# A change to a kernel

A Trainium2 kernel in raw Bass. Each change is traced through the code before it is run; then its result is given, and at the end why.

## The inputs

From the reference program:

~~~python
D_MODEL = 1024
BATCH = 1
SEQ = 2048
DEPTH = 1
DEC_BATCH = 8
DEC_SEQ = 4
PAST_LEN = 16384
PAGE_SIZE = 128
MIX_W = D_MODEL
MLSTM_W = MIX_W // 2
NH_M = 4
DV = MLSTM_W // NH_M
DK = DV // 2
CONV_CH = MIX_W - MLSTM_W
CONV_W = 3
D_FF = ((8 * D_MODEL + 3 * 256 - 1) // (3 * 256)) * 256
PLE_DIM = 256
CHUNK = 64
GATE_CAP = 15.0
EPS = 1e-6
PROJ_W = 2 * NH_M * DK + MLSTM_W + 2 * NH_M + MLSTM_W + 3 * CONV_CH
kernel_name = "hymba_mlstm_shortconv_decode_step"
_drawn_inputs = setup_inputs
def setup_inputs(seed: int = 0) -> dict:
    key = jax.random.key(seed)
    ks = jax.random.split(key, 24)
    nrm = jax.random.normal
    f32 = jnp.float32
    d = {}
    d["x_prompt"] = nrm(ks[0], (BATCH, SEQ, D_MODEL), f32)
    d["x_sample"] = nrm(ks[1], (DEC_BATCH, DEC_SEQ, D_MODEL), f32)
    d["p_prompt"] = nrm(ks[2], (DEPTH, BATCH, SEQ, PLE_DIM), f32)
    d["p_sample"] = nrm(ks[3], (DEPTH, DEC_BATCH, DEC_SEQ, PLE_DIM), f32)
    d["state_C"] = 0.5 * nrm(ks[4], (DEPTH, DEC_BATCH, NH_M, DK, DV), f32)
    d["state_n"] = 0.5 * nrm(ks[5], (DEPTH, DEC_BATCH, NH_M, DK), f32)
    d["state_m"] = 1.0 + 0.5 * nrm(ks[6], (DEPTH, DEC_BATCH, NH_M), f32)
    d["state_conv"] = nrm(ks[7], (DEPTH, DEC_BATCH, CONV_W - 1, CONV_CH), f32)
    d["g_mix"] = 1.0 + 0.02 * nrm(ks[8], (DEPTH, D_MODEL), f32)
    d["w_in"] = nrm(ks[9], (DEPTH, D_MODEL, PROJ_W), f32) * D_MODEL ** -0.5
    d["b_ig"] = 0.1 * nrm(ks[10], (DEPTH, NH_M), f32)
    d["b_fg"] = 3.0 + 0.1 * nrm(ks[11], (DEPTH, NH_M), f32)
    d["g_mh"] = 1.0 + 0.02 * nrm(ks[12], (DEPTH, MLSTM_W), f32)
    d["conv_w"] = nrm(ks[13], (DEPTH, CONV_W, CONV_CH), f32) * CONV_W ** -0.5
    d["w_out"] = nrm(ks[14], (DEPTH, MIX_W, D_MODEL), f32) * MIX_W ** -0.5
    d["g_ffn"] = 1.0 + 0.02 * nrm(ks[15], (DEPTH, D_MODEL), f32)
    d["w_gate"] = nrm(ks[16], (DEPTH, D_MODEL, D_FF), f32) * D_MODEL ** -0.5
    d["w_up"] = nrm(ks[17], (DEPTH, D_MODEL, D_FF), f32) * D_MODEL ** -0.5
    d["w_down"] = nrm(ks[18], (DEPTH, D_FF, D_MODEL), f32) * D_FF ** -0.5
    d["w_ple"] = nrm(ks[19], (DEPTH, PLE_DIM, D_MODEL), f32) * PLE_DIM ** -0.5
    d["g_ple"] = 1.0 + 0.02 * nrm(ks[20], (DEPTH, D_MODEL), f32)
    d["w_pg"] = nrm(ks[21], (DEPTH, D_MODEL, D_MODEL), f32) * D_MODEL ** -0.5
    d["g_final"] = 1.0 + 0.02 * nrm(ks[22], (D_MODEL,), f32)
    return d
def setup_inputs(seed=0):
    import zlib
    import numpy as np
    out = dict(_drawn_inputs(seed))
    spreads = {}
    factors = {'g_mh': 8.0, 'g_ffn': 5.001, 'g_ple': 7.965, 'g_final': 2.823}
    for name, (base, spread) in spreads.items():
        noise = np.random.default_rng([zlib.crc32(name.encode()), seed]).standard_normal(out[name].shape)
        drawn = base * np.exp(spread * noise) if base else spread * noise
        out[name] = __import__('jax').numpy.asarray(drawn.astype(out[name].dtype))
    for name, factor in factors.items():
        out[name] = (out[name] * factor).astype(out[name].dtype)
    return out
~~~

## The kernel

This version passes the check below. Parts that the changes do not touch are left out, as marked.

~~~python
from contextlib import ExitStack, nullcontext
import concourse.bass as bass
from concourse import mybir
ALU = mybir.AluOpType
ACT = mybir.ActivationFunctionType
F32 = mybir.dt.float32
F32R = mybir.dt.float32r
BF16 = mybir.dt.bfloat16
ds = bass.ds
P = 128
D = 1024
KC = D // P
NH, DK, DV = 4, 64, 128
# ... lines 14 to 18 left out
EPS = 1e-6
NB_S, NT_S = 8, 4
TS = NB_S * NT_S
TP = 1024
TM = TP + TS
NCH = TP // P
# ... lines 25 to 29 left out
COL_G, COL_O = 2 * NH * DK + NH * DV, 2 * NH * DK + NH * DV + 2 * NH
# ... lines 31 to 36 stand in the diff
        self.n = n
        self.sample = n == 1
        self.T = TM if self.sample else TP
        self.nb = 3 if self.sample else 2
        size = self.T // self.nb
        self.blocks = [(b * size, size) for b in range(self.nb)]
        self.tiles = NCH + self.sample
# ... lines 44 to 47 left out
    def take(self, b):
        self.n[b] += 1
        return self.n[b]
    def skip(self, uses, times=1):
        for b, m in uses.items():
            self.n[b] += m * times
# ... lines 54 to 56 left out
    def take(self, b):
        self.k[b] += 1
        return self.base[b] + self.k[b] + self.i * self.uses[b]
class Chain:
    def __init__(self, eng, sem):
        self.eng, self.sem, self.n, self.i, self.per, self.start = eng, sem, 0, 0, 0, 0
    def loop(self, i, per):
        self.i, self.per, self.start = i, per, self.n
# ... lines 65 to 67 left out
    def link(self, ins):
        self.n += 1
        ins.then_inc(self.sem, 1)
        self.eng.wait_ge(self.sem, self.n + self.i * self.per)
def build(nc, x_prompt, x_sample, p_prompt, p_sample, state_C, state_n, state_m, state_conv, g_mix, w_in,
# ... lines 73 to 75 left out
    supers = [Super(0), Super(1)]
    stored_x = [nc.dram_tensor(f"stored_x{n}", (P, KC, TM), F32, kind="Internal").ap() for n in range(2)]
    SLOT = TM * 4
    origin = (nc.sbuf_base + 31) // 32 * 32
    def at(name, shape, dt, offset):
        return nc.alloc_sbuf_tensor_at(name, shape, dt, offset=offset)
# ... lines 82 to 85 left out
    R0 = origin + 32 * SLOT
# ... lines 87 to 93 left out
        q.X, q.U, q.home = x_, u_, home
    G, LF, B, M, R1, W, CS, EM = (rows[:, n, :] for n in range(8))
# ... lines 96 to 98 left out
    kwb = at("kwb", [TS, NH, NB_S, DK], F32, R0)
    stage0 = R0 + 5 * SLOT
    kst = at("kst", [P, PAIRS, P], F32, stage0)
# ... lines 102 to 108 stand in the diff
    slab_at = R0 + 8 * SLOT
    wraw = [at(f"wraw{p}", [P, SLAB], F32, slab_at + p * 4096) for p in range(2)]
    whi = [at(f"whi{p}", [P, SLAB], F32R, slab_at + (2 + p) * 4096) for p in range(2)]
    wlo = [at(f"wlo{p}", [P, SLAB], F32R, slab_at + (4 + p) * 4096) for p in range(2)]
    cursor = [slab_at + 6 * 4096]
    def keep(name, shape, dt=F32):
        size = 1
        for n in shape[1:]:
            size *= n
        size *= 2 if dt == BF16 else 4
        t = at(name, shape, dt, cursor[0])
# ... lines 120 to 125 stand in the diff
    batch_s = keep("batch_s", [P, NB_S])
    state = keep("state", [P, PAIRS, DV + 1])
    ones = keep("ones", [P, 1])
    epst = keep("epst", [P, 1])
    neg_half = keep("neg_half", [P, NCH + 1])
    gmix, gffn, gple, gfin = (keep(n, [P, KC]) for n in ("gmix", "gffn", "gple", "gfin"))
# ... lines 132 to 147 left out
    ss4, dm, d2, tt, rr = (sm[:, n, :] for n in range(5))
# ... lines 149 to 154 stand in the diff
    expE = keep("expE", [P, NH, P])
# ... lines 156 to 162 left out
    ss = keep("ss", [P, TM])
# ... lines 164 to 177 left out
    with ExitStack() as ctx:
        bank = [ctx.enter_context(nc.psum_tensor(f"bank{b}", [P, 512], F32)) for b in range(8)]
# ... lines 180 to 187 left out
        full = [sem(f"full{b}") for b in range(8)]
        free = [sem(f"free{b}") for b in range(8)]
        dve_own, pool_own = sem("dve_own"), sem("pool_own")
# ... lines 191 to 197 stand in the diff
        x_in = [sem(f"x_in{t}") for t in range(NCH)]
# ... lines 199 to 222 left out
            return eng.Fori(first, last) if last - first > 1 else nullcontext(first)
# ... lines 224 to 234 stand in the diff
            lf_fills(banks, q)
# ... lines 236 to 255 left out
        def _(sp):
# ... lines 257 to 282 left out
            for q in supers:
                X, v, s0 = q.X, S[q.n], q.slab0
                par = s0 % 2
                if q.n == 0:
                    banks.skip(TILE_USES, NCH)
                    was_read(sp, banks, 2, 3)
                    sp.dma_start(stored_x[0][:, :, 0:q.T], q.home[:, :, 0:q.T]).then_inc(v["x_stored"], 16)
                    for p in range(2):
                        sp.dma_start(xs[p][:, :], x_prompt[0, TP + p * P:TP + (p + 1) * P, :])\
# ... lines 292 to 298 stand in the diff
                            src = x_prompt[0, ds(i * 2 * P + (TP + (2 + p) * P), P), :]
                            sp.wait_ge(free[3], tile0 + 2 * i + p + 2)
# ... lines 301 to 307 left out
                if q.n == 0:
                    sp.wait_ge(free[3], tile0 + NCH)
# ... lines 310 to 377 left out
                for g in range(4):
# ... lines 379 to 390 stand in the diff
                    sp.wait_ge(S[1]["x_stored"], 16 * supers[1].tiles)
# ... lines 392 to 412 left out
        def _(pe):
# ... lines 414 to 416 left out
            def product(q, no, bk, p, kc, n, b, src=(AH, AL), begins=False, ready=None):
                b0, bl = q.blocks[b]
                pe.wait_ge(free[bk], no)
# ... lines 420 to 430 left out
                    last = nc.tensor.matmul(o, lo[:, k, cols_], mh, start=False, stop=k == kc - 1)
# ... lines 432 to 442 stand in the diff
                pe.wait_ge(v["staged"], c + 1)
                pe.wait_ge(free[2], f.exponent)
# ... lines 445 to 451 stand in the diff
                    last = nc.tensor.matmul(bank[3][0:n, h * n:(h + 1) * n], kst[:, h // 2, 0:n], qz[:, h, 0:n],
# ... lines 453 to 514 left out
            def to_tokens(f, src, t, bk0, n=P):
                for m in range(2):
                    pe.wait_ge(free[bk0 + m], f.take(bk0 + m))
                    for c in range(4):
# ... lines 519 to 533 stand in the diff
                uses = {0: nb, 1: nb}
                if q.n == 0:
                    for t in range(NCH):
                        pe.wait_ge(x_in[t], 16)
# ... lines 538 to 544 stand in the diff
                            ready=lambda b, k: pe.wait_ge(v["low"], KC * b + k + 1))
# ... lines 546 to 554 stand in the diff
                    pe.wait_ge(free[5], columns)
                    for r, row in enumerate((CS, LF, EM)):
                        for t in range(q.tiles):
# ... lines 558 to 563 left out
                    for j in range(PAIRS):
                        for b0, bl in q.blocks:
                            bk, no = pairs[k]
                            pe.wait_ge(free[bk], no)
# ... lines 568 to 656 left out
                def embedding_tokens():
# ... lines 658 to 668 left out
                    if q.sample:
                        pe.wait_ge(free[6], banks.take(6))
                        for c in range(2):
                            last = nc.tensor.transpose(bank[6][:, c * TS:(c + 1) * TS], pst_s[0:TS, c * P:(c + 1) * P],
                                                       ident[0:TS, 0:TS])
                        last.then_inc(full[6], 1)
                s = s0 + 25
# ... lines 676 to 683 stand in the diff
                    slab_ready(s)
                    for n in range(4):
                        for b in range(nb):
# ... lines 687 to 692 stand in the diff
                def up_chunk(f, s, p, first):
# ... lines 694 to 720 left out
                for size, before in ((4, 16), (2, 20)):
                    for c in range(size):
# ... lines 723 to 736 stand in the diff
                assert s == s0 + SLABS
            for t in range(q.tiles):
# ... lines 739 to 742 left out
        def _(act):
            banks = Banks()
            act.sem_inc(hi_done, 2)
            act.wait_ge(consts_made, 1)
            def next_high(s, i=0, step=0):
                p = s % 2
# ... lines 749 to 759 stand in the diff
                src = next_x[:, c, b0:b0 + bl] if normed == "normed" and q.n else tmp[m % 3][:, 0:bl]
                nc.scalar.activation(AH[:, c, b0:b0 + bl], src, ACT.Copy).then_inc(v[high], 1)
            def chunk_exps(v, n0, c, p, n=P):
# ... lines 763 to 766 left out
                for h in range(NH):
                    last = nc.scalar.activation(expE[0:n, h, 0:n], bank[2][0:n, h * n:(h + 1) * n], ACT.Exp,
                                                bias=colst[p][0:n, h:h + 1])
# ... lines 770 to 774 left out
            def chunk_squares(v, n0, c, n=P):
                f = ChunkFills(n0, c)
                act.wait_ge(free[3], f.score + 1)
                for bk, no, hs in ((4, f.out01, (0, 1)), (5, f.out23, (2, 3))):
                    act.wait_ge(full[bk], no)
                    for h in hs:
                        o = (h % 2) * (DV + 1)
                        last = nc.scalar.activation(expE[0:n, h, :], bank[bk][0:n, o:o + DV], ACT.Square,
                                                    scale=DV ** -0.5, accum_out=ss4[0:n, h:h + 1])
                last.then_inc(v["sq_done"], 1)
            def chunk_out(n0, c, tok, n=P):
                act.wait_ge(full[7], ChunkFills(n0, c).h_t)
                for h in range(NH):
                    last = nc.scalar.activation(X[:, 4 + h, tok], bank[7][:, h * n:(h + 1) * n], ACT.Copy,
                                                scale=gmh[:, h:h + 1])
                last.then_inc(free[7], 1)
            for q in supers:
                X, U, v, s0, nb = q.X, q.U, S[q.n], q.slab0, q.nb
# ... lines 793 to 811 left out
                else:
                    act.wait_ge(S[0]["x4"], supers[0].nb * (KC + 1))
                    act.wait_ge(v["low"], KC * nb)
                    nc.scalar.activation(y_stage[:, :, :], U[:, :, 0:P], ACT.Copy).then_inc(S[0]["y_staged"], 1)
                next_high(s0 + 1)
                for b in range(nb):
# ... lines 818 to 825 stand in the diff
                act.wait_ge(v["lf_abs"], nb + 1)
                nc.scalar.activation(EM[0:NH, 0:q.T], EM[0:NH, 0:q.T], ACT.Ln, bias=1.0).then_inc(v["lf_soft"], 1)
                def next_tile(f, i, p, n=P):
# ... lines 829 to 834 left out
                    tok = ds(t * P, P) if n == P else slice(TP, TM)
# ... lines 836 to 844 left out
                def finished_tile(f, i, p, stage_next):
# ... lines 846 to 858 left out
                    for m in range(2):
                        nc.scalar.activation(y_rows[:, m * 512:(m + 1) * 512], bank[2 + m][:, :], ACT.Copy,
                                             scale=y_roots[:, 0, 0:1]).then_inc(free[2 + m], 1)
# ... lines 862 to 894 left out
                def mixer_turn(i, sample=False):
                    f = Fills(banks, i, loop_uses)
                    k = nb % 2
                    for n in range(4):
# ... lines 899 to 906 left out
                        for b0, bl in q.blocks:
                            no = f.take(k % 2)
# ... lines 909 to 953 left out
                for first, last in ((0, 2), (2, 4)):
                    with act.Fori(first, last) as i:
                        f = Fills(banks, i, uses)
                        k = 0
                        for p in range(2):
                            next_high(s + p + 1, i, 2)
                            for b0, bl in q.blocks:
                                act.wait_ge(free[k % 2], f.take(k % 2) + 1)
                                act.wait_ge(v["res_sum"], k + 1 + 2 * nb * i)
                                nc.scalar.activation(tmp[k % 2][:, 0:bl], X[:, 2 * i + p, b0:b0 + bl], ACT.Square)\
                                    .then_inc(v["res_sq"], 1)
                                k += 1
                    if last == 2:
# ... lines 967 to 981 stand in the diff
# ... lines 982 to 985 left out
                    for b, (b0, bl) in enumerate(q.blocks):
                        act.wait_ge(free[3 + b], f.take(3 + b) + 1)
                        nc.scalar.activation(hid[:, 0, hc, b0:b0 + bl], sl[:, b0:b0 + bl], ACT.Copy).then_inc(v["h_hi"], 1)
# ... lines 989 to 993 left out
                with act.Fori(0, 4) as g:
# ... lines 995 to 998 left out
                    for n in range(4):
                        next_high(s + 9 + n, g, 12)
                        if n >= 2:
                            for b0, bl in q.blocks:
                                act.wait_ge(v["e_sum"], k + 1 + 2 * nb * g)
                                nc.scalar.activation(tmp[k % 2][:, 0:bl], U[:, 2 * g + n - 2, b0:b0 + bl], ACT.Square)\
                                    .then_inc(v["e_sq"], 1)
# ... lines 1006 to 1009 left out
                for size in (4, 2):
                    for c in range(size):
                        up_chunk(banks, s, 0, c, count)
# ... lines 1013 to 1019 stand in the diff
                        for n in range(KC // size * nb):
                            no = banks.take(6 + k % 2)
                            if size == 2:
                                c, (b0, bl) = k // nb, q.blocks[k % nb]
                                act.wait_ge(free[6 + k % 2], no + 1)
                                nc.scalar.activation(AH[:, c, b0:b0 + bl], X[:, c, b0:b0 + bl], ACT.Copy).then_inc(v["x3_hi"], 1)
                            k += 1
                        s += 1
                def gate_block(no, i, k, b):
                    b0, bl = q.blocks[b]
                    act.wait_ge(full[k % 2], no)
# ... lines 1031 to 1062 left out
        def _(dve):
# ... lines 1064 to 1126 left out
            for q in supers:
                X, U, v, s0, nb = q.X, q.U, S[q.n], q.slab0, q.nb
                T = q.T
# ... lines 1130 to 1149 left out
                for b in range(nb):
                    dve.sem_inc(free[5 + b], 1)
# ... lines 1152 to 1154 left out
                for b, (b0, bl) in enumerate(q.blocks):
                    dve.wait_ge(full[b % 2], banks.take(b % 2))
                    nc.vector.tensor_scalar(G[0:2 * NH, b0:b0 + bl], bank[b % 2][0:2 * NH, 0:bl], bias8[:, 0:1], None,
                                            ALU.add).then_inc(free[b % 2], 1)
                lf = lf_fills(banks, q)
                own.link(nc.vector.tensor_copy(pair_rows[:, :, :].rearrange("p j (hh d) -> p (j hh) d", hh=2),
                                               ident[0:NH, 0:NH].unsqueeze(2).to_broadcast([NH, NH, DK])))
                own.link(nc.vector.memset(W[0:NH, 0:T], 1.0))
                own.link(nc.vector.memset(W[0:NH, 0:TP:P], 0.0))
                if q.sample:
# ... lines 1165 to 1174 stand in the diff
                own.link(nc.vector.tensor_tensor_scan(M[0:NH, 0:TP], LF[0:NH, 0:TP], G[0:NH, 0:TP], carry[:, 0:1],
                                                      ALU.add, ALU.max))
# ... lines 1177 to 1193 left out
                for a, z, n, m0 in spans:
# ... lines 1195 to 1197 left out
                    own.link(nc.vector.tensor_tensor(W[0:NH, a:z].rearrange("p (c n) -> p c n", **by), r1,
                                                     mprev[:, m0:m0 + k].unsqueeze(2).to_broadcast([NH, k, n]), ALU.add))
                    end = R1[0:NH, a + n - 1:z:n].unsqueeze(2).to_broadcast([NH, k, n])
# ... lines 1201 to 1206 stand in the diff
                if q.sample:
# ... lines 1208 to 1210 left out
                for j in range(PAIRS):
                    for b0, bl in q.blocks:
                        bk, no = pairs[k]
                        dve.wait_ge(full[bk], no)
                        nc.vector.scalar_tensor_tensor(qw[:, j, b0:b0 + bl], X[:, j, b0:b0 + bl], QSCALE,
                                                       bank[bk][:, 0:bl], ALU.mult, ALU.mult).then_inc(free[bk], 1)
# ... lines 1217 to 1233 left out
                def mixer_turn(i, sample=False):
# ... lines 1235 to 1244 left out
                    for b, (b0, bl) in enumerate(q.blocks):
                        dve.wait_ge(free[turns[nb + b][0]], turns[nb + b][1] + 1)
                        bk, no = turns[2 * nb + b]
# ... lines 1248 to 1250 left out
                    for b in range(2):
                        bk, no = turns[2 * nb + nb - 1 - b]
# ... lines 1253 to 1274 left out
                    for b, (b0, bl) in enumerate(q.blocks):
                        bk, no = turns[3 * nb + b]
# ... lines 1277 to 1324 left out
                def embedding_low():
# ... lines 1326 to 1338 left out
                    if q.sample:
                        banks.take(6)
                        dve.wait_ge(v["p_hi"], NCH // 2 + 1)
                        nc.vector.tensor_tensor(hid[:, 1, 0:2, TP:TM], bank[6][:, 0:2 * TS].rearrange("p (c n) -> p c n", c=2),
                                                hid[:, 0, 0:2, TP:TM], ALU.subtract).then_inc(free[6], 1)
                for first, last in ((0, 2), (2, 4)):
                    dve.wait_ge(v[f"reload{first // 2}"], 16)
                    with dve.Fori(first, last) as i:
                        f = Fills(banks, i, uses)
                        k = 0
                        for p in range(2):
                            for b0, bl in q.blocks:
                                dve.wait_ge(full[k % 2], f.take(k % 2))
                                x = X[:, 2 * i + p, b0:b0 + bl]
                                nc.vector.tensor_tensor(x, x, bank[k % 2][:, 0:bl], ALU.add).then_inc(free[k % 2], 1)
                                k += 1
# ... lines 1355 to 1366 stand in the diff
                        dve.wait_ge(free[b], f.take(b) + 1)
                        dve.wait_ge(full[3 + b], f.take(3 + b))
                        nc.vector.tensor_tensor(sl[:, b0:b0 + bl], sl[:, b0:b0 + bl], bank[3 + b][:, 0:bl], ALU.mult)\
                            .then_inc(free[3 + b], 1)
                    for b, (b0, bl) in enumerate(q.blocks):
                        dve.wait_ge(v["h_hi"], count + b + 1)
                        nc.vector.tensor_tensor(hid[:, 1, hc, b0:b0 + bl], sl[:, b0:b0 + bl], hid[:, 0, hc, b0:b0 + bl],
                                                ALU.subtract).then_inc(v["h_lo"], 1)
                def down(f, low_too):
                    for k in range(KC * nb):
                        c, (b0, bl) = k // nb, q.blocks[k % nb]
                        no = f.take(6 + k % 2)
                        dve.wait_ge(full[6 + k % 2], no)
# ... lines 1380 to 1385 left out
                def final_low(k):
                    c, (b0, bl) = k // nb, q.blocks[k % nb]
                    dve.wait_ge(v["x3_hi"], k + 1)
                    nc.vector.tensor_tensor(AL[:, c, b0:b0 + bl], X[:, c, b0:b0 + bl], AH[:, c, b0:b0 + bl],
                                            ALU.subtract).then_inc(v["x3_lo"], 1)
# ... lines 1391 to 1400 left out
                for size in (4, 2):
                    for c in range(size):
# ... lines 1403 to 1417 stand in the diff
                    g_, x = sl[:, b0:b0 + bl], X[:, 2 * i + k // nb, b0:b0 + bl]
                    own.link(nc.vector.tensor_tensor(g_, g_, U[:, 2 * i + k // nb, b0:b0 + bl], ALU.mult))
                    nc.vector.tensor_tensor(x, x, g_, ALU.add).then_inc(v["x4"], 1)
# ... lines 1421 to 1463 left out
        def _(pool):
            banks = Banks()
            pool.sem_inc(lo_done, 2)
            for v in S:
                for name in ("res_sum", "e_sum"):
                    pool.sem_inc(v[name], 1)
            pool.sem_inc(S[1]["x_kept"], 1)
            made = Chain(pool, pool_own)
# ... lines 1472 to 1474 left out
            made.link(nc.gpsimd.memset(sm[:, :, :], 0.0))
            def select(t, pattern, base, cm, op, fill):
                made.link(nc.gpsimd.affine_select(out=t, in_=t, compare_op=op, fill=fill, base=base, pattern=pattern,
# ... lines 1478 to 1483 stand in the diff
            select(batch_s[:, :], [[-NT_S, NB_S]], 0, 1, ALU.is_ge, 0.0)
            select(batch_s[:, :], [[NT_S, NB_S]], NT_S - 1, -1, ALU.is_ge, 0.0)
            pool.sem_inc(consts_made, 1)
            def next_low(s, i=0, step=0):
                p = s % 2
                pool.wait_ge(hi_done, s + 3 + step * i)
                nc.gpsimd.tensor_tensor(wlo[p][:, :], wraw[p][:, :], whi[p][:, :], ALU.subtract).then_inc(lo_done, 1)
            def clear_sums(v, q, name):
                nc.gpsimd.memset(ss[:, 0:q.T], 0.0).then_inc(v[name], 1)
# ... lines 1493 to 1505 left out
            for q in supers:
                X, U, v, s0, nb = q.X, q.U, S[q.n], q.slab0, q.nb
# ... lines 1508 to 1544 left out
                qkv_part(PARTS[0])
# ... lines 1546 to 1553 stand in the diff
                for b, k in qkv_uses(q).items():
# ... lines 1555 to 1558 left out
                def stage_scores(c, tok, n=P):
                    pool.wait_ge(full[7], n0[7] + 2 * c - 1)
                    stage_keys(tok, n)
                    made.link(nc.gpsimd.tensor_copy(vst[:, :, 0:n], X[:, 4:8, tok]))
                def stage_keys(tok, n=P):
                    made.link(nc.gpsimd.tensor_copy(kst[:, :, 0:n], X[:, 2:4, tok]))
# ... lines 1565 to 1571 stand in the diff
                        r = slice(half * DK, (half + 1) * DK)
                        made.link(nc.gpsimd.tensor_copy(qwz[r, half:NH:2, 0:n], qw[r, :, tok]))
                    made.link(nc.gpsimd.tensor_copy(colst[p][0:n, 0:12].rearrange("p (r h) -> p r h", r=3), cols[0:n, :, c, :]))
                    nc.gpsimd.tensor_copy(colst[p][:, 12:14], decay[:, :, c if n == P else 0]).then_inc(v["staged"], 1)
                def root(c, n=P):
                    pool.wait_ge(v["root_in"], c + 1)
                    nc.gpsimd.tensor_tensor(rr[0:n, :], tt[0:n, :], neg_half[0:n, 0:NH], ALU.pow).then_inc(v["root_done"], 1)
# ... lines 1579 to 1597 left out
                def stage_sample():
# ... lines 1599 to 1604 left out
                    for half in range(2):
# ... lines 1606 to 1609 left out
                        pool.sem_inc(batch_queries, 1)
# ... lines 1611 to 1617 left out
                banks.skip(qkv_uses(q), 4)
# ... lines 1619 to 1625 stand in the diff
                chunk(3, 0)
# ... lines 1627 to 1635 left out
                if q.sample:
# ... lines 1637 to 1642 stand in the diff
                        next_low(s + p + 1, i, 2)
# ... lines 1644 to 1649 stand in the diff
                pool.wait_ge(v["low2"], KC * nb)
                clear_sums(v, q, "e_sum")
                with pool.Fori(0, 4) as g:
                    for n in range(12):
                        next_low(s + n + 1, g, 12)
                        if n >= 10:
                            for b in range(nb):
                                add_square(v, q, "e_sum", "e_sq", (n - 10) * nb + b, b, 2 * nb * g)
                s += 48
# ... lines 1659 to 1664 stand in the diff
                    roots_of_x(S[1]["x_root"], 0, NCH)
# ... lines 1666 to 1672 left out
                for g in range(4):
# ... lines 1674 to 1680 stand in the diff
                if q.n == 0:
                    banks.skip({5 + b: 1 for b in range(supers[1].nb)})
# ... lines 1683 to 1714 left out
~~~

## The check

Each version is built for the chip and then run in the instruction-level simulator with its race detector on. The run must end, and the outputs must be finite and agree with the reference within bounds. A version can fail by a data race, a semaphore race, a deadlock, NaN or inf, wrong values, a read of memory that it has not written, or a refusal by the build. The simulator fills memory that was never written with NaN and refuses most reads of bytes that still belong to an earlier tile. The race detector takes semaphore waits and drains, with what follows from them, as order. Queue order serves between TensorE's matmuls and transposes, except in the row-tile case below; on another engine it does not order a compute instruction's write after an earlier compute instruction's read, whatever the distance. It also counts as data races, when nothing orders them, two engines on one PSUM bank and 32-partition quadrant, reads included; two matmuls from different row tiles of one tiling mode into one bank and quadrant; and two Pool instructions in which different Q7 cores both read or both write the same 16 partitions, the cores being counted from each operand's start partition. A wait on an engine's compute instruction covers its earlier compute instructions. Most reads of SBUF or PSUM bytes last written under another tensor's name are refused, padding included.

## Change 1, to the kernel above

~~~diff
--- before.py
+++ after.py
@@ -31,6 +31,7 @@
 COL_B = COL_O + NH * DV
 COL_C = COL_B + 512
 COL_H = COL_C + 512
+HI = 32
 N_CONSTS = 2 + 4 + 3 + 1 + 8
 class Super:
     def __init__(self, n):
@@ -102,7 +103,9 @@
     qz = at("qz", [P, NH, P], F32, stage0 + 1024)
     qwz = at("qwz", [P, NH, P], F32, stage0 + 3072)
     vst = at("vst", [P, NH, P], F32, stage0 + 5120)
-    rz = at("rz", [P, P], F32, stage0 + 7168)
+    rz = at("rz", [P, P], F32R, stage0 + 7168)
+    R1_parts = at("R1_parts", [P, TM], F32R, R0 + 4 * SLOT)
+    R1_high = at("R1_high", [P, TM], F32R, R0 + 2 * SLOT)
     cv = at("cv", [P, TM], F32, R0 + 7 * SLOT)
     qb = at("qb", [P, NH, NB_S, TS], F32, R0 + 4 * SLOT)
     pst = at("pst", [P, NCH, PLE], F32, R0 + 6 * SLOT)
@@ -120,6 +123,7 @@
         cursor[0] += (size + 31) // 32 * 32
         return t
     ident = keep("ident", [P, P])
+    pick = keep("pick", [P, NH], F32R)
     identb = keep("identb", [P, P], BF16)
     causal = keep("causal", [P, P], BF16)
     causal_s = keep("causal_s", [P, NB_S, NT_S], BF16)
@@ -149,6 +153,8 @@
     sq_tile = keep("sq_tile", [P, 2])
     x_sums = keep("x_sums", [P, NCH + 1])
     x_roots = keep("x_roots", [P, NCH + 1])
+    means = keep("means", [P, NCH + 1])
+    mean_roots = keep("mean_roots", [P, NCH + 1])
     y_sums = keep("y_sums", [P, 3, 2])
     y_roots = keep("y_roots", [P, 3, 2])
     mix0 = cursor[0]
@@ -191,7 +197,7 @@
         names = ["x_landed0", "x_landed1", "x_sq", "x_kept", "x_root", "x_stored", "x_back", "normed", "high", "low",
                  "softcap", "lf_abs", "lf_soft", "rows_made", "rows_exp", "stage_clear", "staged", "conv_done",
                  "sq_done", "root_in", "root_done", "sig_o", "merged", "mix_hi", "mix_lo", "reload0", "reload1", "p_landed",
-                 "p_hi", "res_sq", "res_sum", "normed2", "high2", "low2", "e_sq", "e_sum", "e_done",
+                 "p_hi", "res_sq", "res_sum", "res_mean", "res_root", "e_mean", "e_root", "normed2", "high2", "low2", "e_sq", "e_sum", "e_done",
                  "h_hi", "h_lo", "x3_hi", "x3_lo", "x4", "gain_in", "y_staged", "y_sq", "y_root", "y_gained",
                  "y_out0", "y_out1", "y_out2"]
         S = [{n: sem(f"{n}_{q}") for n in names} for q in range(2)]
@@ -224,11 +230,16 @@
         def qkv_uses(q):
             return {0: q.nb, 1: q.nb, 2: 2, 3: 2}
         def lf_fills(banks, q):
-            return [banks.take(2 + b) for b in range(q.nb)]
+            return [banks.take(5 + b) for b in range(q.nb)]
         def prep_fills(banks, q):
             columns = banks.take(5)
             pairs = [(6 + k % 2, banks.take(6 + k % 2)) for k in range(PAIRS * q.nb)]
             return columns, pairs, banks.take(4)
+        def norm_fills(banks, q):
+            return banks.take(4), [(5 + b, banks.take(5 + b)) for b in range(q.nb)]
+        def embedding_fills(banks, q):
+            return banks.take(7), [(6 + b % 2, banks.take(6 + b % 2)) for b in range(q.nb)]
+        E_BLOCKS = {1: (0, 1), 2: (2,)}
         def qkv_skip(banks, q):
             for b in range(q.nb):
                 banks.take(b % 2)
@@ -292,7 +303,7 @@
                             .then_inc(S[1][f"x_landed{p}"], 16)
                     banks.skip({5 + b: 1 for b in range(q.nb)})
                 slab(s0 + 2, par, w_in_v[:, :, P:2 * P])
-                tile0 = banks.n[3] + 1
+                tile0 = banks.n[3]
                 with sp.Fori(0, 3) as i:
                     for p in range(2):
                         if q.n == 0:
@@ -379,12 +390,14 @@
                     banks.take(2 + g)
                 if q.sample:
                     banks.take(6)
-                banks.skip({0: 4 * q.nb, 1: 4 * q.nb, 6: q.nb})
+                banks.skip({0: 4 * q.nb, 1: 4 * q.nb})
+                norm_fills(banks, q)
                 banks.skip({0: 4 * q.nb, 1: 4 * q.nb})
                 for b in range(q.nb):
                     banks.skip({b: FF, 3 + b: FF})
-                banks.skip({6: 6 * 4 * q.nb + q.nb, 7: 6 * 4 * q.nb})
-                sp.wait_ge(v["e_done"], KC)
+                embedding_fills(banks, q)
+                banks.skip({6: 6 * 4 * q.nb, 7: 6 * 4 * q.nb})
+                sp.wait_ge(v["e_done"], KC * q.nb)
                 sp.dma_start(gain_row[:, :], g_final.rearrange("(a d) -> a d", a=1).to_broadcast([P, D])).then_inc(v["gain_in"], 16)
                 if q.n == 0:
                     was_filled(sp, banks, 6, 7)
@@ -432,11 +445,13 @@
                 last.then_inc(full[bk], 1)
             def slab_ready(s):
                 pe.wait_ge(lo_done, s + 3)
-            def sum_over_features(q, bk=6):
-                for b0, bl in q.blocks:
-                    pe.wait_ge(free[bk], banks.take(bk))
-                    nc.tensor.matmul(bank[bk][:, 0:bl], ones[:, 0:1].to_broadcast([P, P]), ss[:, b0:b0 + bl],
-                                     start=True, stop=True).then_inc(full[bk], 1)
+            def column_sums(q, fill, bk):
+                pe.wait_ge(free[bk], fill)
+                for t in range(q.tiles):
+                    n = P if t < NCH else TS
+                    last = nc.tensor.matmul(bank[bk][0:n, t:t + 1], ss[:, t * P:t * P + n], ones[:, 0:1],
+                                            start=True, stop=True)
+                last.then_inc(full[bk], 1)
             def chunk_scores(v, n0, c, n=P):
                 f = ChunkFills(n0, c)
                 mask = causal[:, :] if n == P else causal_s[:, :, :].rearrange("p b t -> p (b t)")
@@ -445,7 +460,7 @@
                 for h in range(NH):
                     e = bank[2][0:n, h * n:(h + 1) * n]
                     nc.tensor.matmul(e, identb[:, 0:n], mask, start=True, stop=False)
-                    last = nc.tensor.matmul(e, ident[:, h:h + 1].to_broadcast([P, n]), rz[:, 0:n], start=False, stop=True)
+                    last = nc.tensor.matmul(e, pick[:, h:h + 1].to_broadcast([P, n]), rz[:, 0:n], start=False, stop=True)
                 last.then_inc(full[2], 1)
                 pe.wait_ge(free[3], f.score)
                 for h in range(NH):
@@ -519,15 +534,15 @@
                         last = nc.tensor.transpose(bank[bk0 + m][0:n, c * P:(c + 1) * P],
                                                    src[:, m * 4 + c, t * P:t * P + n], ident[:, :])
                     last.then_inc(full[bk0 + m], 1)
-            def spread_roots(q, b, no):
+            def spread_roots(q, b, bk, no, roots):
                 b0, bl = q.blocks[b]
-                pe.wait_ge(free[5 + b], no)
+                pe.wait_ge(free[bk], no)
                 for t in range(b0 // P, (b0 + bl - 1) // P + 1):
                     a, z = max(b0, t * P), min(b0 + bl, (t + 1) * P)
                     n = P if t < NCH else TS
-                    last = nc.tensor.matmul(bank[5 + b][:, a - b0:z - b0], x_roots[0:n, t:t + 1].to_broadcast([n, P]),
+                    last = nc.tensor.matmul(bank[bk][:, a - b0:z - b0], roots[0:n, t:t + 1].to_broadcast([n, P]),
                                             ident[0:n, a - t * P:z - t * P], start=True, stop=True)
-                last.then_inc(full[5 + b], 1)
+                last.then_inc(full[bk], 1)
             for q in supers:
                 X, U, v, s0, nb = q.X, q.U, S[q.n], q.slab0, q.nb
                 par = s0 % 2
@@ -538,7 +553,7 @@
                         to_features(banks, xin[t])
                         if t % 4 == 3:
                             pe.wait_ge(v["x_root"], t // 4 + 1)
-                            spread_roots(q, t // 4, banks.take(5 + t // 4))
+                            spread_roots(q, t // 4, 5 + t // 4, banks.take(5 + t // 4), x_roots)
                 slab_ready(s0)
                 for b in range(nb):
                     product(q, banks.take(b % 2), b % 2, par, KC, 0, b, begins=b == 0,
@@ -546,9 +561,9 @@
                 was_read(pe, banks, 0, 1)
                 for b, no in enumerate(lf_fills(banks, q)):
                     b0, bl = q.blocks[b]
-                    pe.wait_ge(free[2 + b], no)
-                    nc.tensor.matmul(bank[2 + b][0:NH, 0:bl], ident[0:2 * NH, NH:2 * NH], G[0:2 * NH, b0:b0 + bl],
-                                     start=True, stop=True).then_inc(full[2 + b], 1)
+                    pe.wait_ge(free[5 + b], no)
+                    nc.tensor.matmul(bank[5 + b][0:NH, 0:bl], ident[0:2 * NH, NH:2 * NH], G[0:2 * NH, b0:b0 + bl],
+                                     start=True, stop=True).then_inc(full[5 + b], 1)
                 def gate_rows():
                     columns, pairs, over_chunk = prep_fills(banks, q)
                     pe.wait_ge(v["rows_exp"], 3)
@@ -676,8 +691,6 @@
                 linear(q, s, uses, lambda b, k: pe.wait_ge(v["mix_lo"], KC * b + k + 1), middle=embedding_tokens,
                        first_block=(lambda: chunk_transposes(v, n0, NCH, TS)) if q.sample else None)
                 s += 8
-                pe.wait_ge(v["res_sum"], KC * nb + 2)
-                sum_over_features(q)
                 was_read(pe, banks, 2, 3, 4, 5, 6)
                 k = 0
                 for p in range(2):
@@ -687,6 +700,14 @@
                             product(q, banks.take(k % 2), k % 2, s % 2, 2, n, b, (hid[:, 0], hid[:, 1]),
                                     begins=n == 0 and b == 0)
                             k += 1
+                        if p == 0 and n == 0:
+                            columns, spread = norm_fills(banks, q)
+                            pe.wait_ge(v["res_sum"], KC * nb + 2)
+                            column_sums(q, columns, 4)
+                        if p == 0 and n == 1:
+                            pe.wait_ge(v["res_root"], q.tiles - NCH + 1)
+                            for b in range(nb):
+                                spread_roots(q, b, *spread[b], mean_roots)
                     s += 1
                 def normed_ready(b, k):
                     pe.wait_ge(v["low2"], KC * b + k + 1)
@@ -723,14 +744,19 @@
                         up_chunk(banks, s, s % 2, False)
                         s += 2
                         if size == 4 and c == 0:
+                            columns, spread = embedding_fills(banks, q)
                             pe.wait_ge(v["e_sum"], KC * nb + 2)
-                            sum_over_features(q)
+                            column_sums(q, columns, 7)
+                        if size == 4 and c in E_BLOCKS:
+                            pe.wait_ge(v["e_root"], q.tiles - NCH + 1)
+                            for b in E_BLOCKS[c][:nb - E_BLOCKS[c][0]]:
+                                spread_roots(q, b, *spread[b], mean_roots)
                     down(banks, s, s % 2, size, before)
                     s += size
                 def next_roots():
                     pe.wait_ge(S[1]["x_root"], 2)
                     for b in range(supers[1].nb):
-                        spread_roots(supers[1], b, banks.take(5 + b))
+                        spread_roots(supers[1], b, 5 + b, banks.take(5 + b), x_roots)
                 linear(q, s, uses, lambda b, k: pe.wait_ge(v["x3_lo"], k * nb + b + 1),
                        middle=next_roots if q.n == 0 else None)
                 s += 8
@@ -749,11 +775,6 @@
                 act.wait_ge(landed[p], 16 * (s // 2 + 1) + 8 * step * i)
                 act.wait_ge(slab_begun, s + 1 + step * i)
                 nc.scalar.activation(whi[p][:, :], wraw[p][:, :], ACT.Copy).then_inc(hi_done, 1)
-            def roots(q, bk=6):
-                for b0, bl in q.blocks:
-                    act.wait_ge(full[bk], banks.take(bk))
-                    nc.scalar.activation(ss[:, b0:b0 + bl], bank[bk][:, 0:bl], ACT.Sqrt, bias=epst[:, 0:1],
-                                         scale=1.0 / D).then_inc(free[bk], 1)
             def high_of_normed(v, q, m, normed, high):
                 c, (b0, bl) = m % KC, q.blocks[m // KC]
                 act.wait_ge(v[normed], m + 1)
@@ -818,8 +839,8 @@
                     banks.take(b % 2)
                 for b, no in enumerate(lf_fills(banks, q)):
                     b0, bl = q.blocks[b]
-                    act.wait_ge(full[2 + b], no)
-                    nc.scalar.activation(EM[0:NH, b0:b0 + bl], bank[2 + b][0:NH, 0:bl], ACT.Abs).then_inc(v["lf_abs"], 1)
+                    act.wait_ge(full[5 + b], no)
+                    nc.scalar.activation(EM[0:NH, b0:b0 + bl], bank[5 + b][0:NH, 0:bl], ACT.Abs).then_inc(v["lf_abs"], 1)
                 nc.scalar.activation(G[0:NH, 0:q.T], G[0:NH, 0:q.T], ACT.Tanh, scale=1.0 / GATE_CAP).then_inc(v["softcap"], 1)
                 act.wait_ge(v["lf_abs"], nb)
                 nc.scalar.activation(EM[0:NH, 0:q.T], EM[0:NH, 0:q.T], ACT.Exp, scale=-1.0).then_inc(v["lf_abs"], 1)
@@ -967,15 +988,20 @@
                         embedding_high()
                 banks.skip(uses, 4)
                 s += 8
-                roots(q)
+                def embedding_out(m):
+                    if m % (4 * nb) == 0:
+                        next_high(s + 1 + m // (4 * nb))
+                    b0, bl = q.blocks[m % nb]
+                    act.wait_ge(full[m % 2], banks.take(m % 2))
+                    nc.scalar.activation(U[:, m // nb, b0:b0 + bl], bank[m % 2][:, 0:bl], ACT.Copy).then_inc(free[m % 2], 1)
+                for m in range(2 * nb):
+                    embedding_out(m)
                 for m in range(KC * nb):
-                    n, (b0, bl) = m // nb, q.blocks[m % nb]
-                    if m % (4 * nb) == 0:
-                        next_high(s + 1)
-                        s += 1
-                    act.wait_ge(full[m % 2], banks.take(m % 2))
-                    nc.scalar.activation(U[:, n, b0:b0 + bl], bank[m % 2][:, 0:bl], ACT.Copy).then_inc(free[m % 2], 1)
+                    if m + 2 * nb < KC * nb:
+                        embedding_out(m + 2 * nb)
                     high_of_normed(v, q, m, "normed2", "high2")
+                s += 2
+                norm_fills(banks, q)
                 def up_chunk(f, s, i, hc, count):
                     next_high(s + 1, i, 12)
                     for b, (b0, bl) in enumerate(q.blocks):
@@ -1013,7 +1039,7 @@
                         count += nb
                         s += 2
                         if size == 4 and c == 0:
-                            roots(q)
+                            embedding_fills(banks, q)
                     k = 0
                     for m in range(size):
                         next_high(s + 1)
@@ -1165,10 +1191,10 @@
                     own.link(nc.vector.memset(W[0:NH, TP:TM:NT_S], 0.0))
                 dve.wait_ge(v["lf_soft"], 1)
                 for b, (b0, bl) in enumerate(q.blocks):
-                    nc.vector.scalar_tensor_tensor(LF[0:NH, b0:b0 + bl], bank[2 + b][0:NH, 0:bl], 0.0, EM[0:NH, b0:b0 + bl],
-                                                   ALU.min, ALU.subtract).then_inc(free[2 + b], 1)
+                    nc.vector.scalar_tensor_tensor(LF[0:NH, b0:b0 + bl], bank[5 + b][0:NH, 0:bl], 0.0, EM[0:NH, b0:b0 + bl],
+                                                   ALU.min, ALU.subtract).then_inc(free[5 + b], 1)
                 for b in range(nb):
-                    dve.wait_ge(free[2 + b], lf[b] + 1)
+                    dve.wait_ge(free[5 + b], lf[b] + 1)
                 dve.wait_ge(v["softcap"], 1)
                 own.link(nc.vector.tensor_scalar(G[0:NH, 0:T], G[0:NH, 0:T], GATE_CAP, None, ALU.mult))
                 own.link(nc.vector.tensor_tensor_scan(B[0:NH, 0:T], W[0:NH, 0:T], LF[0:NH, 0:T], 0.0, ALU.mult, ALU.add))
@@ -1201,6 +1227,9 @@
                     own.link(nc.vector.tensor_tensor(LF[0:NH, a:z].rearrange("p (c n) -> p c n", **by),
                                                      CS[0:NH, a:z].rearrange("p (c n) -> p c n", **by), end, ALU.add))
                 dve.sem_inc(v["rows_made"], 1)
+                own.link(nc.vector.tensor_copy(R1_high[0:NH, 0:T], R1[0:NH, 0:T]))
+                own.link(nc.vector.tensor_tensor(R1_parts[0:NH, 0:T], R1[0:NH, 0:T], R1_high[0:NH, 0:T], ALU.subtract))
+                own.link(nc.vector.tensor_copy(R1_parts[HI:HI + NH, 0:T], R1_high[0:NH, 0:T]))
                 columns, pairs, over_chunk = prep_fills(banks, q)
                 dve.wait_ge(full[5], columns)
                 stripe = bank[5][:, 0:3 * (NCH + 1) * NH].rearrange("p (r c h) -> p r c h", r=3, h=NH)
@@ -1355,12 +1384,22 @@
                     if last == 2:
                         embedding_low()
                 banks.skip(uses, 4)
+                def mean_squares(bk, no, name):
+                    dve.wait_ge(full[bk], no)
+                    for a, z, n in ((0, NCH, P),) + (((NCH, NCH + 1, TS),) if q.sample else ()):
+                        nc.vector.tensor_scalar(means[0:n, a:z], bank[bk][0:n, a:z], 1.0 / D, EPS, ALU.mult, ALU.add)\
+                            .then_inc(v[name], 1)
+                    dve.wait_ge(v[name], q.tiles - NCH + 1)
+                    dve.sem_inc(free[bk], 1)
+                columns, spread = norm_fills(banks, q)
+                mean_squares(4, columns, "res_mean")
                 def root(b):
-                    b0, bl = q.blocks[b]
-                    dve.wait_ge(free[6], banks.take(6) + 1)
-                    own.link(nc.vector.reciprocal(ss[:, b0:b0 + bl], ss[:, b0:b0 + bl]))
-                    return ss[:, b0:b0 + bl]
+                    dve.wait_ge(full[5 + b], spread[b][1])
+                    return bank[5 + b][:, 0:q.blocks[b][1]]
                 Normalised(q, X, gffn, root, "normed2", "high2", "low2").step(KC * nb)
+                dve.wait_ge(v["normed2"], KC * nb)
+                for b in range(nb):
+                    dve.sem_inc(free[5 + b], 1)
                 banks.skip(uses, 4)
                 def up_chunk(f, hc, count):
                     for b, (b0, bl) in enumerate(q.blocks):
@@ -1403,15 +1442,21 @@
                         up_chunk(banks, c, count)
                         count += nb
                         if size == 4 and c == 0:
-                            for b0, bl in q.blocks:
-                                dve.wait_ge(free[6], banks.take(6) + 1)
-                                own.link(nc.vector.reciprocal(ss[:, b0:b0 + bl], ss[:, b0:b0 + bl]))
-                        if size == 4 and c:
-                            for e in range(3 * (c - 1), min(3 * c, KC)):
-                                nc.vector.scalar_tensor_tensor(U[:, e, 0:T], U[:, e, 0:T], gple[:, e:e + 1], ss[:, 0:T],
-                                                               ALU.mult, ALU.mult).then_inc(v["e_done"], 1)
+                            columns, spread = embedding_fills(banks, q)
+                            mean_squares(7, columns, "e_mean")
+                        if size == 4 and c in E_BLOCKS:
+                            for b in E_BLOCKS[c][:nb - E_BLOCKS[c][0]]:
+                                b0, bl = q.blocks[b]
+                                bk, no = spread[b]
+                                dve.wait_ge(full[bk], no)
+                                for e in range(KC):
+                                    x = U[:, e, b0:b0 + bl]
+                                    nc.vector.scalar_tensor_tensor(x, x, gple[:, e:e + 1], bank[bk][:, 0:bl],
+                                                                   ALU.mult, ALU.mult).then_inc(v["e_done"], 1)
+                                dve.wait_ge(v["e_done"], KC * (b + 1))
+                                dve.sem_inc(free[bk], 1)
                     down(banks, size == 2)
-                dve.wait_ge(v["e_done"], KC)
+                dve.wait_ge(v["e_done"], KC * nb)
                 def gate_block(no, i, k, b):
                     b0, bl = q.blocks[b]
                     dve.wait_ge(free[k % 2], no + 1)
@@ -1478,6 +1523,7 @@
                                                   channel_multiplier=cm))
             for t in (ident, identb):
                 select(t[:, :], [[-1, P]], 0, 1, ALU.not_equal, 1.0)
+            made.link(nc.gpsimd.tensor_tensor(pick[:, :], ident[:, 0:NH], ident[:, HI:HI + NH], ALU.add))
             select(causal[:, :], [[1, P]], 0, -1, ALU.is_ge, NEG)
             select(causal_s[:, :, :], [[NT_S, NB_S], [1, NT_S]], 0, -1, ALU.is_ge, NEG)
             select(causal_s[:, :, :], [[-NT_S, NB_S], [0, NT_S]], 0, 1, ALU.is_ge, NEG)
@@ -1546,8 +1592,9 @@
                 qkv_part(PARTS[1])
                 columns, pairs, over_chunk = prep_fills(banks, q)
                 pool.wait_ge(full[4], over_chunk)
-                for t in (qz[:, :, :], qwz[:, :, :], rz[:, :]):
+                for t in (qz[:, :, :], qwz[:, :, :]):
                     nc.gpsimd.memset(t, 0.0).then_inc(v["stage_clear"], 1)
+                nc.gpsimd.tensor_tensor(rz[:, :], ident[:, :], ident[:, :], ALU.subtract).then_inc(v["stage_clear"], 1)
                 pool.wait_ge(v["stage_clear"], 3)
                 was_read(pool, banks, 4, 5, 6, 7)
                 n0 = list(banks.n)
@@ -1565,7 +1612,8 @@
                     for half in range(2):
                         r = slice(half * DK, (half + 1) * DK)
                         made.link(nc.gpsimd.tensor_copy(qz[r, half:NH:2, 0:n], X[r, 0:2, tok]))
-                    made.link(nc.gpsimd.tensor_copy(rz[0:NH, 0:n], R1[0:NH, tok]))
+                    for part in (0, HI):
+                        made.link(nc.gpsimd.tensor_copy(rz[part:part + NH, 0:n], R1_parts[part:part + NH, tok]))
                 def stage_outputs(c, p, tok, n=P):
                     pool.wait_ge(full[6], ChunkFills(n0, c).state - 1)
                     for half in range(2):
@@ -1619,7 +1667,7 @@
                 if q.n == 0:
                     banks.skip(TILE_USES)
                 with pool.Fori(0, 3) as i:
-                    made.loop(i, 2 * 8)
+                    made.loop(i, 2 * 9)
                     chunk(i, 0)
                     chunk(i, 1)
                 made.done(3)
@@ -1637,6 +1685,11 @@
                     banks.skip({2: 2, 3: 2, 6: 2})
                 was_filled(pool, banks, 4, 5, 7)
                 clear_sums(v, q, "res_sum")
+                def inverse_means(mean, root_):
+                    pool.wait_ge(v[mean], q.tiles - NCH + 1)
+                    for a, z, n in ((0, NCH, P),) + (((NCH, NCH + 1, TS),) if q.sample else ()):
+                        nc.gpsimd.tensor_tensor(mean_roots[0:n, a:z], means[0:n, a:z], neg_half[0:n, a:z], ALU.pow)\
+                            .then_inc(v[root_], 1)
                 s = s0 + 25
                 with pool.Fori(0, 4) as i:
                     for p in range(2):
@@ -1644,6 +1697,7 @@
                         for b in range(nb):
                             add_square(v, q, "res_sum", "res_sq", p * nb + b, b, 2 * nb * i)
                 s += 8
+                inverse_means("res_mean", "res_root")
                 for p in range(2):
                     next_low(s + 1)
                     s += 1
@@ -1659,6 +1713,8 @@
                 for n in range(18):
                     next_low(s + 1)
                     s += 1
+                    if n == 2:
+                        inverse_means("e_mean", "e_root")
                 if q.n == 0:
                     pool.wait_ge(S[1]["x_sq"], NCH + 1)
                     made.link(nc.gpsimd.tensor_copy(x_sums[0:TS, NCH:NCH + 1], sq_tile[0:TS, 0:1]))
@@ -1674,7 +1730,9 @@
                     banks.take(2 + g)
                 if q.sample:
                     banks.take(6)
-                banks.skip({0: 12 * nb, 1: 12 * nb, 6: 2 * nb})
+                banks.skip({0: 12 * nb, 1: 12 * nb})
+                norm_fills(banks, q)
+                embedding_fills(banks, q)
                 for b in range(nb):
                     banks.skip({b: FF, 3 + b: FF})
                 banks.skip({6: 24 * nb, 7: 24 * nb})
~~~

### Trace

1. The hunks in order.
 - Constant `HI = 32`.
 - `rz` becomes F32R. `R1_parts` goes at R0+4*SLOT, `R1_high` at R0+2*SLOT.
 - New keeps `pick`, `means`, `mean_roots`, and four semaphore names per super.
 - `lf_fills` moves from banks 2+b to 5+b. `norm_fills`, `embedding_fills` and `E_BLOCKS` are new.
 - SP: `tile0`, the skip totals and the `e_done` target.
 - PE: `column_sums` replaces `sum_over_features`, `chunk_scores` uses `pick`, and `spread_roots` gains bank and roots arguments.
 - ACT: `roots` is removed, lf moves bank, and `embedding_out` runs two columns ahead.
 - DVE: lf banks, the R1 split, `mean_squares`, and e scaling per block.
 - Pool: `pick`, the `rz` clear, two `rz` copies, `2 * 9` links, `inverse_means`, and totals.

2. Do the new rows overwrite live data? SLOT = 1056*4 = 4224 bytes. `G, LF, B, M, R1, ...` are eight rows of a tensor whose allocation line is left out. The offsets (stage0 at slot 5, slabs at slot 8) fit `R1_parts` on R1 and `R1_high` on B. The three DVE instructions run after the last printed uses of B and R1: copy to `R1_high`, subtract into `R1_parts`, copy of high to partitions 32..35. Each is an `own.link`, so each is complete before the next reads. The subtract is elementwise at equal addresses, with both SBUF inputs starting in quadrant 0. Pool later reads `R1_parts`, which wrote those bytes under that name.

3. Does `qb`, also at R0+4*SLOT, cover bytes that the sample chunk reads? Its row is 4*8*32*4 = 4096 bytes. The sample columns 1024..1055 occupy bytes 4096..4223. They are disjoint, so no read under another name follows. `kwb` is 8192 bytes and stops below slot 2 at 8448.

4. Is Pool ordered after the split, given that `rows_made` is incremented before it? DVE reaches `dve.wait_ge(full[5], columns)` and the pair products only after the links. PE's third pair fill (banks 6, 7, 6, 7) needs DVE's `free[6]`. `over_chunk` follows the pairs, and Pool waits `full[4]` for it. That chain carries the order.

5. `rz` contents. `ident - ident` clears all 128 partitions in F32R, the third `stage_clear` increment, and the wait for 3 still holds. The copies write rows 0..3 and 32..35. Column h of `pick` has ones at h and 32+h, so the matmul sums low and high parts of R1. `pick` is made after the linked `ident` selects. Pool tensor_tensor writing F32R is what `wlo` already does. The copy starting at partition 32 counts its cores from there, but the clear is waited for and each copy is linked, so no two differing cores are unordered.

6. Pool chain count per chunk: keys 1, values 1, qz 2, rz 2, qwz 2, colst 1, total 9. `made.loop(i, 2 * 9)` agrees.

7. lf on banks 5..7. The earlier fills there are the x root spreads, released by `dve.sem_inc(free[5 + b], 1)`; PE waits `free[5 + b]` at the taken number. ACT's Abs precedes `lf_soft`, which DVE awaits before reading the bank, so the two engines do not meet in it. DVE then frees it, and `columns` on 5 and pairs on 6/7 wait for later numbers. SP's `tile0` dropped its 1 because bank 3 no longer has an lf fill: tile 0 is read at free = 1 + n + 1 = `tile0 + 2`. This holds for tile 7 too.

8. Fill numbers on every engine. Residual: one of bank 4, one each of 5+b. Embedding: bank 7 column sums, then 6, 7 and (nb=3) 6 again. PE, ACT and DVE take `embedding_fills` at size 4, c == 0, before the `down` fills of those banks. SP and Pool only need totals. `E_BLOCKS[2][:nb - 2]` is empty for nb=2 and (2,) for nb=3. `E_BLOCKS[1][:nb]` is (0, 1).

9. `column_sums`: each matmul has M = 128 or 32, N = 1, its own column and `start=True`. The Trainium skill's PSUM page says a first_mm clears bits, not data, so earlier finished columns survive. `mean_squares` reads rows 0:32 only for column 8. Its wait is `q.tiles - NCH + 1`: 1 for super 0, 2 for the sample super, matching the increments. `mean_roots` is rewritten for e only after PE's later `full[7]`, hence after the residual spreads read it.

10. Is there a deadlock at the residual? PE does n=0 products, column sums, n=1 products, then waits `res_root`. ACT evacuates 2*nb blocks first, so the n=1 products get free banks. DVE takes `full[4]`, Pool makes the roots before its next `next_low`, and the first embedding slab is already converted by the loop's last trip. In ACT's middle trip m = 2*nb, `embedding_out(4*nb)` needs the second slab begun. Pool converts it after `inverse_means`, and its high half was issued at m = 0. The last trips evacuate nothing more. No cycle appears.

11. Deadlock at the e norm? Call the first slab here S. Pool converts S+1, S+2, S+3, then waits `e_mean`. That needs only PE's c=0 chunk (S, S+1) and column sums. PE's c=1 chunk needs S+2 and S+3, both given before the wait; the spreads follow. `next_high` for S+3 needs S+2 begun, which PE does without e roots. Block 2 in bank 6 waits for DVE's release at c=1, and PE asks at c=2. It drains.

12. Removed waits. ACT's `roots` wait on `full[6]` stood before the first U write, and DVE's release of bank 6 went with it. `embedding_out` now starts after `full[0]`, which PE posts after the whole output product and after the split embedding is available. Earlier U users in left-out mixer lines cannot be traced, but they feed that product. `ss` is cleared for e after `low2`, which follows the spreads and so the column sums. The roots AP moves to PSUM; `root(b)` waits `full[5 + b]`, and release waits for all `normed2`.

13. `e_done` now counts KC*nb, and SP, DVE's block waits KC*(b+1) and the final wait agree. Added space is 32+64+64 bytes. Semaphores grow by 8 to 108 in that list, with the chip limit at 256 per the Trainium skill's quick reference.

14. Forecast: no printed line leads to a fault. The riskiest access is Pool's read of `R1_parts` after the early `rows_made`; the linked DVE writes before the pair releases close it. The residual doubt lies in left-out readers of B, R1 and U.

Verdict before the run: it passes the check (chance of passing: 80 in 100).

### Result

The version passed the check.

## Why change 1 passed

A near version deadlocked:

~~~text
DeadlockException: Deadlock detected!
simulate(): machine quiescent with 18 timeline(s) still parked — deadlock:
  core 0 I-10569: parked on SemWait { wait: SyncWait { sync_type: semaphore, id: 107, ant_name: Some("slab_begun"), wait_mode: sem_ge_imm, wait_value: Some(87), wait_reg: None }, receive_overhead_ns: 8 }
  core 0 I-13066: parked on SemWait { wait: SyncWait { sync_type: semaphore, id: 116, ant_name: Some("free0"), wait_mode: sem_ge_imm, wait_value: Some(60), wait_reg: None }, receive_overhead_ns: 11 }
[cut]
~~~

From that version to this one:

~~~diff
--- before.py
+++ after.py
@@ -748,6 +748,6 @@
                             pe.wait_ge(v["e_sum"], KC * nb + 2)
                             column_sums(q, columns, 7)
+                        if size == 4 and c in E_BLOCKS:
                             pe.wait_ge(v["e_root"], q.tiles - NCH + 1)
-                        if size == 4 and c in E_BLOCKS:
                             for b in E_BLOCKS[c][:nb - E_BLOCKS[c][0]]:
                                 spread_roots(q, b, *spread[b], mean_roots)
~~~

The riskiest place is the embedding norm's PE wait on `e_root`. Pool raises it in `inverse_means("e_mean", "e_root")`, reached only `if n == 2`, after its `next_low` calls have split slabs S+1, S+2 and S+3. Splitting S+3 needs ACT's high half, and ACT's conversion of slab s waits `act.wait_ge(slab_begun, s + 1 + step * i)`.

In this version the wait stands under `if size == 4 and c in E_BLOCKS`. `E_BLOCKS` starts at 1, so PE waits only after the c = 1 `up_chunk`, which uses S+2 and S+3. Pool therefore gets past S+3 and makes the roots.

In the near version the wait stood under `c == 0`, after slabs S and S+1 only. PE had not begun S+2, ACT could not convert S+3, Pool could not reach `inverse_means`, and PE waited for ever.

The message agrees. Pool's additions give S = s0 + 25 + 8 + 2 + 48 = s0 + 83. With s0 = 0 for the first super (its line is left out), S+3 is 86, whose wait value is 87: the parked `slab_begun` wait. The message names no engine; the printed wait on `slab_begun` is ACT's. The parked `free0` wait is likely a consequence.

The rule, from the code: a wait must not stand before the work its increment depends on.

The trace in hindsight. The forecast was right. Step 11 decided it: "`next_high` for S+3 needs S+2 begun, which PE does without e roots" is the cycle that the near version closed. One clause is false, in step 12: "DVE's release of bank 6" was ACT's, the `.then_inc(free[bk], 1)` on the removed `ACT.Sqrt`; DVE only waited on `free[6]`. The verdict does not rest on it. Recounted: 9 links per chunk, 160 bytes of new keeps, 108 listed semaphores.

Steps 2, 4 and 12 rest partly on left-out lines: the rows' allocation, the `over_chunk` product and the mixer's users of U. Step 7's "This holds for tile 7 too" meets no printed wait, since the loop's last trip, `tile0 + 7`, is for tile 5 and `tile0 + NCH` for tile 6. The pass settles the doubt of step 14 about readers of B, R1 and U for the simulator, not for the chip.

To carry over. When a norm's roots are made on another engine between weight-slab conversions, check that the consumer's wait comes after it has begun every slab whose beginning the conversions before the roots wait for.
